# A change to a kernel

A Trainium2 kernel in raw Bass. Each change is traced through the code before it is run; then its result is given, and at the end why.

## The inputs

From the reference program:

~~~python
D_MODEL = 1024
BATCH = 1
SEQ = 256
DEPTH = 2
CHUNK = 64
N_MIXERS = 2
N_GLA_LAYERS = (DEPTH + 1) // 2
N_LRU_LAYERS = DEPTH // 2
EPS = 1e-6
GLA_HEADS = 4
GLA_DK = D_MODEL // 2 // GLA_HEADS
GLA_DV = D_MODEL // GLA_HEADS
GLA_QK = GLA_HEADS * GLA_DK
GLA_VD = GLA_HEADS * GLA_DV
GLA_GATE_RANK = 16
GLA_GATE_TAU = 16.0
GLA_IN = 2 * GLA_QK + 2 * GLA_VD + GLA_GATE_RANK
LRU_WIDTH = D_MODEL
LRU_BLOCKS = 4
LRU_BLOCK_W = LRU_WIDTH // LRU_BLOCKS
CONV_W = 4
LRU_C = 8.0
N_EXPERTS = 16
N_GROUPS = 4
EXPERTS_PER_GROUP = N_EXPERTS // N_GROUPS
TOP_K = 2
D_EXPERT = 512
DEPTH_2 = 1
GRID_W = 64
CTX_LEN = 256
CONV_W_2 = 3
M_HEADS = 4
M_HEAD_DIM = 128
M_WIDTH = M_HEADS * M_HEAD_DIM
M_CHUNK = 64
A_HEADS = 4
A_SUB_DIM = 64
A_V_DIM = 2 * A_SUB_DIM
A_WIDTH = A_HEADS * A_V_DIM
Q_BLOCK = 128
ROPE_BASE = 10000.0
ROPE_FREQS = A_SUB_DIM // 4
S_HEADS = 8
S_HEAD_DIM = 64
S_WIDTH = S_HEADS * S_HEAD_DIM
S_GROUPS = 2
S_STATE = 128
S_CHUNK = 64
D_FF = 2816
N_BRANCH = 3
N_MOD = 6
def setup_inputs(seed=0):
    out = dict(first_inputs(seed))
    for name, value in second_inputs(seed + 1).items():
        if name != "x":
            out[name + "_2"] = value
    return out
def setup_inputs(seed=0):
    import zlib
    import numpy as np
    out = dict(_drawn_inputs(seed))
    spreads = {}
    factors = {'lru_b_r': 8.0,
     'lru_b_i': 8.0,
     'norm1_g_2': 3.977,
     'norm2_g_2': 3.55,
     'm_conv_b_2': 64.0,
     'm_igate_b_2': 48.711,
     'm_norm_g_2': 8.0,
     'a_qnorm_g_2': 8.0,
     'a_knorm_g_2': 8.0,
     'a_lambda_2': 8.0,
     'a_subln_g_2': 8.0,
     's_conv_b_2': 8.0,
     's_d_2': 64.0,
     's_norm_g_2': 6.748}
    for name, (base, spread) in spreads.items():
        noise = np.random.default_rng([zlib.crc32(name.encode()), seed]).standard_normal(out[name].shape)
        drawn = base * np.exp(spread * noise) if base else spread * noise
        out[name] = __import__('jax').numpy.asarray(drawn.astype(out[name].dtype))
    for name, factor in factors.items():
        out[name] = (out[name] * factor).astype(out[name].dtype)
    return out
~~~

## The kernel

This version passes the check below. Parts that the changes do not touch are left out, as marked.

~~~python
import math
from contextlib import ExitStack
import numpy as np
import concourse.bass as bass
from concourse import mybir
F32 = mybir.dt.float32
F32R = mybir.dt.float32r
ALU = mybir.AluOpType
ACT = mybir.ActivationFunctionType
AX = mybir.AxisListType.X
P = 128
D = 1024
KT = D // P
# ... lines 14 to 89 left out
FRONT = (2, 3, 0, 1)
WITH_GLA_IN = {0: (0, 4), 1: (0, 5), 4: (0, 6), 5: (0, 7)}
BEFORE_GLA_OUT = [(0, i) for i in range(8, 12)]
WITH_ROUTER = [[(1, i) for i in range(4)], [(2, i) for i in range(4)]]
WITH_LRU_IN = {1: (1, 4), 3: (1, 5)}
# ... lines 95 to 100 stand in the diff
    [0, 128, 128, 1, 1, 4, 16, 16, 16, 16, 9, 128, 128, 256, 256, 128, 128, 192]).tolist()
# ... lines 102 to 105 left out
    half = np.arange(P) // SUB
# ... lines 107 to 150 left out
class Count:
    def __init__(self):
        self.at = {}
    def __call__(self, sem, by=1):
        self.at[sem.name] = self.at.get(sem.name, 0) + by
        return self.at[sem.name]
# ... lines 157 to 172 stand in the diff
    f_rows = "(k p) n -> p k n"
    def wide(w, col, kt=KT):
# ... lines 175 to 180 left out
    def plan():
        def mod(which, i):
# ... lines 183 to 193 left out
        for chunk in BEFORE_GLA_OUT[1:]:
# ... lines 195 to 197 left out
        for chunk in WITH_ROUTER[0]:
# ... lines 199 to 210 left out
        for chunk in BEFORE_LRU_OUT:
# ... lines 212 to 214 left out
        for chunk in WITH_ROUTER[1]:
# ... lines 216 to 218 left out
        for col, n in ((U_QK, 4), (U_V, 2), (U_AV, 2), (U_O, 2), (U_AK, 2)):
            for j in range(n):
                yield "u", wide(win, col + 256 * j)
        for j, chunk in enumerate(WITH_HEADS):
# ... lines 223 to 225 left out
        for col, n in ((U_XBC, 4), (U_MERGE, 12)):
            for j in range(n):
                yield "u", wide(win, col + 256 * j)
        for half in range(2):
# ... lines 230 to 250 left out
    with ExitStack() as ctx:
        def sb(name, shape):
            return ctx.enter_context(nc.sbuf_tensor(name, shape, F32))
        sems = {}
        def sem(name):
            if name not in sems:
                sems[name] = ctx.enter_context(nc.semaphore(name))
            return sems[name]
# ... lines 259 to 266 left out
        hh = sb("hh", [P, KT, TC])
        mods = sb("mods", [P, 4, 48])
# ... lines 269 to 275 stand in the diff
        inv = sb("inv", [P, 4, TC])
        w_lr = sb("w_lr", [P, KT, 16])
# ... lines 278 to 321 left out
        def again(at=0):
            used[0] = at
        ident, ones = con[:, C_ID:C_ID + P], con[:, C_ONE:C_ONE + P]
# ... lines 325 to 330 left out
        def col(name, j=0, n=1):
            return cols[:, COL[name] + j:COL[name] + j + n]
        banks = [ctx.enter_context(nc.psum_tensor(f"bank{i}", [P, 512], F32))[:, :] for i in range(8)]
        def unit_bank(n, kind, b):
            if kind == "gate":
                return banks[b]
            return banks[2 + b] if UNITS[n][0] == "full" else banks[1]
        def unit_view(n, kind, b):
# ... lines 339 to 348 stand in the diff
        again()
# ... lines 350 to 388 left out
        mod_row = room(2, 512)
# ... lines 390 to 421 left out
        a_st = cond_t[:, 0:16].rearrange("p (b n) -> p b n", b=2)
# ... lines 423 to 444 left out
        merged_low.append(room(4, T, of=work_rounded))
# ... lines 446 to 466 left out
        marks = {}
# ... lines 468 to 499 left out
        for hd in range(S_H):
# ... lines 501 to 532 left out
        def _(pe):
# ... lines 534 to 536 left out
            def weights(what, kt):
                g = slot[0]
                assert SLOTS[g][0] == what, (g, SLOTS[g][0], what)
                pe.wait_ge(landed[g % RING], 16 * (g // RING + 1))
                slot[0] += 1
                return ring[:, g % RING, :].rearrange("p (k n) -> p k n", k=kt)
            def free_slot(sem_, value, back=1):
                freed[slot[0] - back] = (sem_, value)
            def close(banks_, ins):
                ins.then_inc(banks_.ready, 1)
                banks_.step()
# ... lines 548 to 648 left out
            def input_turned(src, name):
                for pair in range(4):
                    ps = to_dve.fill(pe)
                    for k in range(2):
                        for t in range(TT):
                            ins = pe.transpose(ps[:, (2 * k + t) * P:(2 * k + t + 1) * P],
                                               src[:, t, (2 * pair + k) * P:(2 * pair + k + 1) * P], ident)
                    close(to_dve, ins)
# ... lines 657 to 663 stand in the diff
                        between()
# ... lines 665 to 678 stand in the diff
                for m in range(4):
                    ins = pe.transpose(ps[:, m * P:(m + 1) * P], mod_row[:, n % 2, m * P:(m + 1) * P], ident)
                close(to_dve, ins)
                marks["mod_turned", n] = to_dve.n
            def x_turned():
                pe.wait_ge(sem("first_rows"), 16 * len(first))
# ... lines 685 to 698 stand in the diff
            def residual_out(what, rhs, which, j):
# ... lines 700 to 707 left out
            def residual_split(which, j):
                n = IN_NTH[slot[0]]
                slot[0] += 1
                for m in range(2):
# ... lines 712 to 714 left out
                    for k in range(KT):
                        if j == 1 and m == 0 and k % 4 == 0:
                            pe.wait_ge(sem("y_low"), 2 * which + k // 4 + 1)
# ... lines 718 to 740 left out
            pe.wait_ge(to_act.taken, low_rank)
            for m in range(4):
                ps = to_dve.fill(pe)
                close(to_dve, pe.matmul(ps[:, 0:T], w_gate_up[:, m * P:(m + 1) * P], g_lr[0:16, :],
# ... lines 745 to 764 stand in the diff
# ... lines 765 to 772 left out
            pe.wait_ge(to_dve.taken, keys_in)
            pe.wait_ge(to_act.taken, values_in)
# ... lines 775 to 785 left out
            pe.wait_ge(to_dve.taken, states_in)
# ... lines 787 to 796 left out
            mod_chunk(*BEFORE_GLA_OUT[0])
# ... lines 798 to 814 stand in the diff
# ... lines 815 to 831 left out
# ... lines 832 to 843 stand in the diff
# ... lines 844 to 850 left out
# ... lines 851 to 856 stand in the diff
# ... lines 857 to 886 left out
                def pair_in(n, kind):
                    for half in range(2):
                        w = [whole_at((n, kind, half, r), 4) for r in range(2)]
# ... lines 890 to 896 stand in the diff
# ... lines 897 to 1008 left out
                for n, (what, _) in enumerate(UNITS):
# ... lines 1010 to 1044 left out
                    elif n == 1:
                        pe.wait_ge(to_dve.taken, to_dve.n)
# ... lines 1047 to 1062 left out
            norm_sum([sq[:, k, 0:T] for k in range(KT)], T, each=sem("sq_ready"))
# ... lines 1064 to 1075 stand in the diff
                    b = m // 2
# ... lines 1077 to 1084 left out
                marks["lru_gate", gate] = to_act.n
# ... lines 1086 to 1098 stand in the diff
                residual_split(1, j)
            experts(1)
            pe.wait_ge(sem("fold_ready"), 1)
            norm_sum([sq_mix[:, k, :] for k in range(KT)], T, each=sem("sq_ready"),
                     lhs=lambda k: sum_w[:, k:k + 1].to_broadcast([P, P]))
# ... lines 1104 to 1173 left out
            for hd in range(M_H):
                for d in range(2):
# ... lines 1176 to 1180 left out
                    mod_chunk(*WITH_HEADS[2 * hd + d])
# ... lines 1182 to 1188 stand in the diff
# ... lines 1189 to 1192 left out
                    close(to_dve, ins)
# ... lines 1194 to 1202 stand in the diff
            spare = [lambda: linear("u", to_act, h, T)] * 12
# ... lines 1204 to 1219 left out
            def a_values(hd):
                pe.wait_ge(to_act.taken, marks["a_pt", 2 * hd + 1])
# ... lines 1222 to 1247 left out
            for t in range(4):
                ps = to_act.fill(pe)
                for j in range(4):
                    ins = pe.transpose(ps[:, j * P:(j + 1) * P], s_x[:, j, t * P:(t + 1) * P], ident)
# ... lines 1252 to 1263 stand in the diff
                    pe.wait_ge(to_dve.taken, s_first + step + 1)
# ... lines 1265 to 1273 left out
            def s_values(step):
                if step == 0:
                    pe.wait_ge(sem("s_xd"), 8)
                    pe.wait_ge(to_dve.taken, s_first + 4)
# ... lines 1278 to 1280 left out
                for i in range(4):
                    for hd, d in ((step - 1, 1), (step, 0)):
                        if 0 <= hd < S_H:
# ... lines 1284 to 1286 left out
                            ins = pe.matmul(s_out_bank(hd)[rows, at], s_xd[:, d, st, hd * 64:(hd + 1) * 64],
                                            s_e[hd % 2][d][:, st, at], start=d == 0 and i == 0, stop=d == 1 and i == 3,
                                            skip_group_check=True)
# ... lines 1290 to 1334 left out
            for b in range(4):
                pe.matmul(banks[4 + b][:, :], f_zero[:, 0:P], f_zero[:, :], start=True, stop=False,
                          skip_group_check=True)
# ... lines 1338 to 1417 left out
                    sp.wait_ge(sem("act_tile_taken"), marks["out", half, t])
# ... lines 1419 to 1421 left out
        def _(act):
# ... lines 1423 to 1427 left out
            def take(dst, src=None, func=ACT.Identity, n=T, parts=P, done=None, **kw):
                ps = tiles.read(act)
                view = ps[0:parts, 0:n] if src is None else src(ps)
                act.activation(dst, view, func, **kw).then_inc(tiles.taken, 1)
                tiles.step()
                if done is not None:
                    act.wait_ge(tiles.taken, tiles.n)
# ... lines 1435 to 1470 left out
            def high_half_in(n, b):
# ... lines 1472 to 1478 left out
                act.activation(high_half(n, b), ring_half(n, b), ACT.Identity).then_inc(sem("half_high"), 1)
# ... lines 1480 to 1486 left out
            def in_high_halves(n):
                g = IN_SPLIT[n]
                act.wait_ge(landed[g % RING], 16 * (g // RING + 1))
                for b in range(2):
                    if n >= 2:
                        act.wait_ge(*in_high_used[n - 2, b])
# ... lines 1493 to 1499 stand in the diff
                    act.activation(out_part(0, which)[:, at, :], src[:, at, :], ACT.Identity).then_inc(sem("y_high"), 1)
                n = 12 + 3 * which
# ... lines 1502 to 1509 stand in the diff
                        in_high_halves(n + 2)
            for dst, src in early:
                act.dma_start(dst, src).then_inc(sem("conditions"), 16)
            act.dma_start(x_in, A["x"][0].rearrange("(t p) n -> p t n", p=P)).then_inc(sem("x_landed"), 16)
            for dst, src in first:
                act.dma_start(dst, src).then_inc(sem("first_rows"), 16)
# ... lines 1516 to 1518 left out
            act.wait_ge(sem("dve_tile_taken"), 1)
            a(act.activation(cond_t[:, :], cols[:, 0:24], ACT.Tanh, scale=0.5), sem("cond_tanh"))
            mods_taken = [0]
            def take_mod():
                n = mods_taken[0]
                mods_taken[0] += 1
# ... lines 1525 to 1530 stand in the diff
            act.activation(low_rank_parts[:, 0], w_lr[:, :, :], ACT.Identity).then_inc(sem("low_rank_high"), 1)
# ... lines 1532 to 1539 left out
# ... lines 1540 to 1546 stand in the diff
            a(act.activation(g_l, g_l, ACT.Ln, bias=one), sem("gla_log"))
# ... lines 1548 to 1554 stand in the diff
# ... lines 1555 to 1558 left out
            for j in range(4):
# ... lines 1560 to 1567 stand in the diff
# ... lines 1568 to 1570 left out
            for j in range(2, 6):
# ... lines 1572 to 1591 stand in the diff
                for i in range(4):
                    t, b = i // 2, i % 2
                    act.wait_ge(sem("dve_tile_ready"), marks["rows", layer, i])
                    act.activation(token_rows[:, 0, t, :, 64 * b:64 * b + 64].rearrange("p j f -> p f j"),
                                   marks["row_bank", layer, i].rearrange("p (f j) -> p f j", j=KT), ACT.Identity)\
# ... lines 1597 to 1604 stand in the diff
                def high(n, kind, half):
# ... lines 1606 to 1609 left out
                    elif i == 2:
                        act.wait_ge(sem("dve_tile_ready"), marks["gathered", layer])
# ... lines 1612 to 1640 left out
                    act.wait_ge(sem("dve_tile_taken"), marks["gathered", layer])
# ... lines 1642 to 1699 left out
# ... lines 1700 to 1707 stand in the diff
                for m in range(8):
                    take(dst[:, m, :], func=ACT.Tanh, scale=0.5, bias=misc[:, b + m:b + m + 1])
            act.wait_ge(sem("lru_log"), 1)
            a(act.activation(l_a, l_r, ACT.Exp))
# ... lines 1712 to 1718 stand in the diff
# ... lines 1719 to 1721 left out
# ... lines 1722 to 1733 stand in the diff
# ... lines 1734 to 1738 left out
            for k in range(KT):
                act.wait_ge(sem("h_ready"), c.now(sem("h_ready")) - KT + k + 1)
                act.activation(hb_high[:, k, :], hh[:, k, :], ACT.Identity).then_inc(sem("hb_high"), 1)
# ... lines 1742 to 1785 left out
            def m_exps(n):
                act.wait_ge(sem("dve_tile_taken"), marks["m_row", n])
                r = 32 * (n % 2) + n // 2
                for st in range(4):
                    e = m_e[:, n % 2, st, :]
                    act.activation(e, e, ACT.Exp, bias=col_c[:, st, r:r + 1]).then_inc(sem("m_exp"), 1)
# ... lines 1792 to 1794 left out
            for hd in range(M_H):
                for d in range(2):
# ... lines 1797 to 1808 stand in the diff
# ... lines 1809 to 1902 left out
        def _(dve):
            c = Count()
            tiles = dve_banks()
            def v(ins, done=s["dve_step"]):
                ins.then_inc(done, 1)
                dve.wait_ge(done, c(done))
            def tt(o, i0, i1, op, done=s["dve_step"]):
                v(dve.tensor_tensor(o, i0, i1, op), done)
            def ts(o, i0, s1, s2, op0, op1=None, done=s["dve_step"]):
                if op1 is None:
                    v(dve.tensor_scalar(o, i0, s1, None, op0), done)
                else:
                    v(dve.tensor_scalar(o, i0, s1, s2, op0, op1), done)
            def stt(o, i0, sc, i1, op0, op1, done=s["dve_step"]):
                v(dve.scalar_tensor_tensor(out=o, in0=i0, scalar=sc, in1=i1, op0=op0, op1=op1), done)
            def take():
                return tiles.read(dve)
            def took(ins):
                ins.then_inc(tiles.taken, 1)
                tiles.step()
                dve.wait_ge(tiles.taken, tiles.n)
# ... lines 1924 to 1929 left out
            mul, add, sub, mx = ALU.mult, ALU.add, ALU.subtract, ALU.max
# ... lines 1931 to 1934 left out
# ... lines 1935 to 1957 stand in the diff
            ps = take()
# ... lines 1959 to 1965 stand in the diff
# ... lines 1966 to 1973 left out
            def out_lows(which, src):
                for half in range(2):
                    dve.wait_ge(sem("y_high"), 2 * which + half + 1)
# ... lines 1977 to 1995 left out
# ... lines 1996 to 2002 stand in the diff
            in_low_halves(1)
            for j in range(4):
                ps = take()
                took(dve.tensor_scalar(g_z[:, j, :], ps[:, 0:T], col("gla_b_gate", j), None, add))
# ... lines 2007 to 2013 stand in the diff
# ... lines 2014 to 2019 left out
            for j in range(4):
# ... lines 2021 to 2035 stand in the diff
                took(dve.tensor_copy(g_kt[:, t, :], ps))
# ... lines 2037 to 2069 left out
            for half in range(2):
                at = slice(4 * half, 4 * half + 4)
# ... lines 2072 to 2081 stand in the diff
            def context_in():
# ... lines 2083 to 2090 left out
            def experts(layer):
# ... lines 2092 to 2094 left out
                dve.wait_ge(sem("act_tile_taken"), marks["scores", layer])
# ... lines 2096 to 2132 left out
                dve.wait_ge(sem("act_tile_taken"), marks["counts", layer])
# ... lines 2134 to 2157 left out
                def picks(first, last):
                    for t in range(TT):
                        to, of = pick[:, t, first:last], numbers[:, first:last]
                        ts(to, of, r_slot[:, 0, t:t + 1], None, ALU.is_equal)
# ... lines 2162 to 2169 stand in the diff
                    i = NTH[n, kind, half]
# ... lines 2171 to 2332 left out
            for j in range(8):
                dve.wait_ge(sem("act_tile_taken"), marks["lru_xb", j])
                ts(l_x[:, j, :], l_xb[:, j, 0:T], col("lru_conv_w", j), col("lru_conv_b", j), mul, add)
# ... lines 2336 to 2343 stand in the diff
                   done=sem("lru_log") if j == 7 else s["dve_step"])
            dve.wait_ge(sem("act_tile_taken"), marks["lru_gate", 1])
# ... lines 2346 to 2349 left out
            def cubic(half):
                dve.wait_ge(sem("act_tile_taken"), marks["lru_g", 2 * half])
# ... lines 2352 to 2362 left out
            stt(l_x, l_x, 0.5, l_m, mul, mul)
# ... lines 2364 to 2375 stand in the diff
            experts(1)
# ... lines 2377 to 2447 left out
                dve.wait_ge(sem("act_tile_taken"), marks["m_qk_in"] - 7 + j)
# ... lines 2449 to 2488 left out
                    dve.wait_ge(sem("act_tile_taken"), marks["a_q_in" if i else "a_k_in"])
# ... lines 2490 to 2522 left out
            for n in range(2 * M_H):
# ... lines 2524 to 2527 left out
                if n + 1 < 2 * M_H:
# ... lines 2529 to 2535 stand in the diff
                if n + 1 < 2 * M_H:
# ... lines 2537 to 2540 left out
            l4 = lam_p.rearrange("p (a b) -> p a b", a=4)
# ... lines 2542 to 2548 stand in the diff
            tt(misc[:, 44:45], misc[:, 43:44], misc[:, 42:43], sub)
            ts(misc[:, 44:45], misc[:, 44:45], -LAM_INIT, None, add)
            def a_most(n):
# ... lines 2552 to 2558 stand in the diff
# ... lines 2559 to 2566 left out
            def s_conv(j):
                dve.wait_ge(sem("act_tile_taken"), marks["s_in", j])
# ... lines 2569 to 2571 left out
            for hd in range(A_H):
                for t in range(TT):
                    n = 2 * hd + t
                    if n + 1 < 2 * A_H:
                        if n:
                            dve.wait_ge(sem("act_tile_ready"), marks["a_pt", n - 1])
# ... lines 2578 to 2580 left out
                    dve.wait_ge(sem("act_tile_taken"), marks["a_exp", n])
# ... lines 2582 to 2631 left out
            dve.wait_ge(sem("act_tile_taken"), marks["s_xt"])
# ... lines 2633 to 2670 left out
                            dve.wait_ge(sem("act_tile_taken"), marks["merge"])
# ... lines 2672 to 2703 left out
                    dve.wait_ge(sem("act_tile_taken"), marks["ff"] + 4 * i + j + 1)
# ... lines 2705 to 2748 left out
~~~

## The check

Each version is built for the chip and then run in the instruction-level simulator with its race detector on. The run must end, and the outputs must be finite and agree with the reference within bounds. A version can fail by a data race, a semaphore race, a deadlock, NaN or inf, wrong values, a read of memory that it has not written, or a refusal by the build. The simulator fills memory that was never written with NaN and refuses most reads of bytes that still belong to an earlier tile.

## Change 1, to the kernel above

~~~diff
--- before.py
+++ after.py
@@ -95,6 +95,8 @@
 WITH_LRU_GATE = [(1, i) for i in range(6, 9)]
 BEFORE_LRU_OUT = [(1, i) for i in range(9, 12)]
 WITH_HEADS = [(2, i) for i in range(4, 12)]
+GROUPS_OF_MODS = [(0, 4, 8), (1, 0, 4), (1, 4, 8), (2, 0, 4), (2, 4, 8)]
+SHARED = 8
 A_ORDER = (4, 5, 6, 7, 0, 1, 2, 3)
 SLOT = 2048
 C_ID, C_ONE, C_SGN, C_EPS, C_IOTA, C_TRI, C_RANGE, C_BACK, C_BASE, C_SLOT, C_BLK, C_ROT, C_COS, C_SIN, C_FWD, C_BWD, C_SEL, C_END = np.cumsum(
@@ -157,16 +159,32 @@
     def now(self, sem):
         return self.at.get(sem.name, 0)
 class Banks:
-    def __init__(self, banks, ready, taken):
+    def __init__(self, banks, ready, taken, turns):
         self.banks, self.ready, self.taken, self.n = banks, ready, taken, 0
+        self.turns, self.open = turns, len(banks)
+    def following(self):
+        b = self.turns[-1] + 1 if self.turns else 0
+        return b if b < self.open else 0
+    def free(self, pe, b):
+        filled = [n for n, at in enumerate(self.turns) if at == b]
+        if filled:
+            pe.wait_ge(self.taken, filled[-1] + 1)
+    def hold(self, pe):
+        self.open = len(self.banks) - 1
+        self.free(pe, self.open)
+        return self.banks[self.open]
+    def release(self):
+        self.open = len(self.banks)
     def fill(self, pe, ahead=0):
         n = self.n + ahead
-        if n >= len(self.banks):
-            pe.wait_ge(self.taken, n - len(self.banks) + 1)
-        return self.banks[n % len(self.banks)]
+        if n == len(self.turns):
+            b = self.following()
+            self.free(pe, b)
+            self.turns.append(b)
+        return self.banks[self.turns[n]]
     def read(self, eng):
         eng.wait_ge(self.ready, self.n + 1)
-        return self.banks[self.n % len(self.banks)]
+        return self.banks[self.turns[self.n]]
     def step(self):
         self.n += 1
 def build(nc, A, out):
@@ -269,7 +287,7 @@
         gains = sb("gains", [P, 6, KT])
         cond = sb("cond", [P, 24])
         cond_t = sb("cond_t", [P, 24])
-        cond_two = sb("cond_two", [P, KT, 2, 16])
+        cond_apart = sb("cond_apart", [P, KT, SHARED - 1 + 32])
         lnt = sb("lnt", [P, TC])
         with nc.sbuf_tensor("inv_rounded", [P, 4, TC], F32R) as inv_rounded:
             pass
@@ -339,10 +357,11 @@
             if UNITS[n][0] == "few":
                 return unit_bank(n, kind, b)[:, 0:P]
             return unit_bank(n, kind, b).rearrange("p (a n) -> p a n", a=2)
+        act_turns, dve_turns = [], []
         def act_banks():
-            return Banks(banks[:4], sem("act_tile_ready"), sem("act_tile_taken"))
+            return Banks(banks[:4], sem("act_tile_ready"), sem("act_tile_taken"), act_turns)
         def dve_banks():
-            return Banks(banks[4:], sem("dve_tile_ready"), sem("dve_tile_taken"))
+            return Banks(banks[4:], sem("dve_tile_ready"), sem("dve_tile_taken"), dve_turns)
         rows_from = ROOM - 1024 - ROW_TILES * P
         again(rows_from)
         prow = room(ROW_TILES, P)
@@ -657,7 +676,7 @@
                     marks[name, pair] = to_dve.n
             pe.wait_ge(sem("cond_ready"), 1)
             mods_done = [0]
-            def mod_chunk(which, i, between=None):
+            def front_chunk(which, i, between=None):
                 ps = to_act.fill(pe)
                 for half in range(2):
                     if half and between is not None:
@@ -665,14 +684,42 @@
                     w = weights("mod", 4)
                     for j in range(4):
                         k = 4 * half + j
-                        lhs = (cond_two[:, k].rearrange("p v r -> p (v r)") if which == 2
-                               else cond[:, k:k + 1].to_broadcast([P, 32]))
-                        ins = pe.matmul(ps[32 * j:32 * j + 32, :], lhs, w[:, j, :], start=half == 0, stop=half == 1)
+                        ins = pe.matmul(ps[32 * j:32 * j + 32, :], cond[:, k:k + 1].to_broadcast([P, 32]), w[:, j, :],
+                                        start=half == 0, stop=half == 1)
                 close(to_act, ins)
                 free_slot(to_act.ready, to_act.n, back=2)
                 free_slot(to_act.ready, to_act.n)
                 marks["mod_row", mods_done[0]] = to_act.n
                 mods_done[0] += 1
+            group, nth, holder = [0], [0], [None, None]
+            def mod_chunk(which, i):
+                layer, first_chunk, n_chunks = GROUPS_OF_MODS[group[0]]
+                n = nth[0]
+                assert (which, i) == (layer, first_chunk + n)
+                if n == 0:
+                    holder[:] = (to_act if n_chunks == 4 else to_dve), None
+                    holder[1] = holder[0].hold(pe)
+                for half in range(2):
+                    w = weights("mod", 4)
+                    for j in range(4):
+                        lhs = cond_apart[:, 4 * half + j, SHARED - 1 - n:SHARED - 1 - n + 32]
+                        ins = pe.matmul(holder[1][32 * j:32 * j + 32, :], lhs, w[:, j, :], start=n == half == 0,
+                                        stop=half == 1 and n == n_chunks - 1, skip_group_check=True)
+                    ins.then_inc(sem("mod_used"), 1)
+                    free_slot(sem("mod_used"), c(sem("mod_used")))
+                nth[0] += 1
+            def mods_turned():
+                assert nth[0] == GROUPS_OF_MODS[group[0]][2]
+                group[0] += 1
+                nth[0] = 0
+                pe.wait_ge(sem("mods_copied"), group[0])
+                holder[0].release()
+                ps = to_dve.fill(pe)
+                for m in range(4):
+                    ins = pe.transpose(ps[:, m * P:(m + 1) * P], mod_row[:, (group[0] - 1) % 2, m * P:(m + 1) * P], ident)
+                close(to_dve, ins)
+                marks["mod_turned", 3 + group[0]] = to_dve.n
+                marks["mods_summed", group[0]] = c.now(sem("mod_used"))
             def mod_turn(n):
                 pe.wait_ge(to_act.taken, marks["mod_row", n])
                 ps = to_dve.fill(pe)
@@ -685,14 +732,15 @@
                 rows_turned(0, 1)
                 pe.wait_ge(sem("x_landed"), 16)
                 input_turned(x_in, "x_turned")
-            mod_chunk(0, FRONT[0], between=x_turned)
-            mod_chunk(0, FRONT[1])
+            front_chunk(0, FRONT[0], between=x_turned)
+            front_chunk(0, FRONT[1])
             mod_turn(0)
             norm_sum([sq[:, k, 0:T] for k in range(KT)], T, each=sem("sq_ready"))
             mod_turn(1)
-            mod_chunk(0, FRONT[2])
-            mod_chunk(0, FRONT[3], between=lambda: mod_turn(2))
+            front_chunk(0, FRONT[2])
+            front_chunk(0, FRONT[3], between=lambda: mod_turn(2))
             mod_turn(3)
+            pe.wait_ge(sem("cond_apart"), 1)
             h = lambda k: hh[:, k, T:TC]
             token = lambda k, t: hh[:, k, t * P:(t + 1) * P]
             hb = lambda k: hh[:, k, :]
@@ -745,20 +793,16 @@
                                         start=True, stop=True))
             mod_chunk(*WITH_GLA_IN[0])
             in_linear(to_act, gla_parts)
-            mod_turn(4)
             mod_chunk(*WITH_GLA_IN[1])
             in_linear(to_act, gla_parts)
-            mod_turn(5)
             in_linear(to_act, gla_parts)
             pe.wait_ge(sem("ctx_landed"), 16)
             input_turned(c_in, "ctx_turned")
             in_by_token(to_act, gla_parts)
             mod_chunk(*WITH_GLA_IN[4])
             in_by_token(to_act, gla_parts)
-            mod_turn(6)
             mod_chunk(*WITH_GLA_IN[5])
             in_by_token(to_act, gla_parts)
-            mod_turn(7)
             in_by_token(to_act, gla_parts)
             values_in = to_act.n
             pe.wait_ge(sem("gla_kdec"), 1)
@@ -798,17 +842,15 @@
             for hd in range(GLA_H):
                 norm_sum([sq[:, j, 0:T] for j in (2 * hd, 2 * hd + 1)], T)
             in_linear(to_act, gla_parts)
-            for i, chunk in enumerate(BEFORE_GLA_OUT[1:]):
+            for chunk in BEFORE_GLA_OUT[1:]:
                 mod_chunk(*chunk)
-                mod_turn(8 + i)
-            mod_turn(11)
+            mods_turned()
             pe.wait_ge(sem("gla_y"), 2)
             residual_out("gla_out", lambda k: g_o[:, k, :], 0, 0)
             for j in range(1, 4):
                 residual_split(0, j)
             def experts(layer):
                 norm_sum([sq[:, k, 0:T] for k in range(KT)], T, each=sem("sq_ready"))
-                mod0 = (12, 24)[layer]
                 mod_chunk(*WITH_ROUTER[layer][0])
                 mod_chunk(*WITH_ROUTER[layer][1])
                 scores = [to_act.fill(pe), to_act.fill(pe, 1)]
@@ -832,12 +874,9 @@
                 ps = to_act.fill(pe)
                 pe.matmul(ps[:, 0:32], fwd, r_rank, start=True, stop=True)
                 close(to_act, pe.matmul(ps[:, 32:64], ones, r_rank, start=True, stop=True))
-                mod_turn(mod0)
-                mod_turn(mod0 + 1)
                 mod_chunk(*WITH_ROUTER[layer][2])
                 mod_chunk(*WITH_ROUTER[layer][3])
-                mod_turn(mod0 + 2)
-                mod_turn(mod0 + 3)
+                mods_turned()
                 def gather(to, j, at):
                     ps = to.fill(pe)
                     for o in range(2):
@@ -851,6 +890,7 @@
                 first_in = to_act.n
                 for j in range(KT):
                     gather(to_act, j, PAIRED)
+                bank_zero = max(j for j in range(KT) if act_turns[first_in + j] == 0)
                 base, lows0 = len(USED) * layer, len(MOE_SPLIT) * layer
                 tiles0, splits0 = TILES_BEFORE[-1] * layer, SPLIT_BEFORE[-1] * layer
                 plain0, ys0, puts0 = PLAIN_BEFORE[-1] * layer, Y_BEFORE[-1] * layer, len(PUT_UNITS) * layer
@@ -890,7 +930,7 @@
                         for j in range(4):
                             k = 4 * half + j
                             if n == 0 and kind == "gate":
-                                pe.wait_ge(to_act.taken, first_in + max(k, KT - 1 - (first_in + KT - 1) % 4) + 1)
+                                pe.wait_ge(to_act.taken, first_in + max(k, bank_zero) + 1)
                             for r in range(2):
                                 at = UNITS[n][1] * P + 64 * r
                                 ins = pe.matmul(unit_bank(n, kind, 0)[64 * r:64 * r + 64, :], x_pair[:, k, at:at + 64],
@@ -1064,12 +1104,9 @@
             for j in range(4):
                 linear("lru_in", to_act, h, T, first=j == 0)
                 marks["lru_xb", 2 * j], marks["lru_xb", 2 * j + 1] = to_act.n - 1, to_act.n
-                if j == 2:
-                    mod_turn(16)
                 if j in WITH_LRU_IN:
                     mod_chunk(*WITH_LRU_IN[j])
             linear("lru_in", to_act, h, T)
-            mod_turn(17)
             for gate in range(2):
                 w = weights("lru_gate", 8)
                 for m in range(8):
@@ -1086,13 +1123,10 @@
             for j, chunk in enumerate(WITH_LRU_GATE):
                 linear("lru_in", to_act, h, T)
                 marks["lru_g", j] = to_act.n
-                if j:
-                    mod_turn(17 + j)
                 mod_chunk(*chunk)
-            for i, chunk in enumerate(BEFORE_LRU_OUT):
+            for chunk in BEFORE_LRU_OUT:
                 mod_chunk(*chunk)
-                mod_turn(20 + i)
-            mod_turn(23)
+            mods_turned()
             pe.wait_ge(sem("lru_y"), 2)
             residual_out("lru_out", lambda k: l_h[:, k, :], 1, 0)
             for j in range(1, 4):
@@ -1182,7 +1216,6 @@
                     a_sum(2 * hd + d)
                     if hd or d:
                         a_turn(2 * hd + d - 1)
-                        mod_turn(28 + 2 * hd + d - 1)
                     pe.wait_ge(sem("m_w"), c(sem("m_w")))
                     ps = to_dve.fill(pe)
                     for st in range(4):
@@ -1194,9 +1227,9 @@
                     if hd and d == 0:
                         norm_sum([m_rc[:, 2, :]], T)
             a_turn(7)
-            mod_turn(35)
             half_linear(hb, TC, 0)
             marks["s_in", 0] = to_act.n
+            mods_turned()
             norm_sum([m_rc[:, 2, :]], T)
             pe.wait_ge(to_act.taken, to_act.n)
             pe.wait_ge(sem("a_rotated"), 8)
@@ -1252,12 +1285,11 @@
                 close(to_act, ins)
             def s_products(g):
                 products(lambda st: s_x[:, 4 + g, st * P:(st + 1) * P], s_x[:, 6 + g, T:TC])
-            s_first = to_dve.n
-            marks["s_first"] = s_first
+            s_first, s_turn = to_dve.n, to_dve.following()
             def s_row_bank(step):
-                return banks[4 + (s_first + step % 2) % 4]
+                return banks[4 + (s_turn + step % 2) % 4]
             def s_out_bank(hd):
-                return banks[4 + (s_first + 2 + hd // 2 % 2) % 4]
+                return banks[4 + (s_turn + 2 + hd // 2 % 2) % 4]
             marks["s_row_bank"], marks["s_out_bank"] = s_row_bank, s_out_bank
             def s_rows(step):
                 if step < 2:
@@ -1493,7 +1525,7 @@
                     act.activation(in_high_half(n, b), in_ring_half(n, b), ACT.Identity).then_inc(sem("in_half_high"), 1)
             residual_in = lambda which: lambda k: (sem("dve_tile_taken"), marks["residual", which, k])
             put_taken = lambda layer: lambda k: (sem("put_taken"), 4 * layer + k // 2 + 1)
-            def out_highs(which, src, ready, chunks=()):
+            def out_highs(which, src, ready):
                 for half in range(2):
                     act.wait_ge(ready, half + 1)
                     at = slice(4 * half, 4 * half + 4)
@@ -1502,8 +1534,6 @@
                 in_high_halves(n)
                 in_high_halves(n + 1)
                 for k in range(KT):
-                    if k // 2 in chunks and k % 2 == 0:
-                        take_mod()
                     act.wait_ge(*residual_in(which)(k))
                     act.activation(sq[:, k, 0:T], x[:, k, :], ACT.Square).then_inc(sem("sq_ready"), 1)
                     if k == 3:
@@ -1525,6 +1555,14 @@
                 if n >= 2:
                     act.wait_ge(sem("dve_tile_ready"), marks["mod_turned", n - 2])
                 take(mod_row[:, n % 2, :], n=512)
+            groups_taken = [0]
+            def take_mods():
+                n = groups_taken[0]
+                groups_taken[0] += 1
+                act.wait_ge(sem("dve_tile_ready"), marks["mod_turned", 2 + n])
+                act.wait_ge(sem("mod_used"), marks["mods_summed", n + 1])
+                bank = banks[3 if GROUPS_OF_MODS[n][2] == 4 else 7]
+                act.activation(mod_row[:, n % 2, :], bank[:, :], ACT.Identity).then_inc(sem("mods_copied"), 1)
             take_mod()
             squares(lambda k: sq[:, k, 0:T], lambda k: (sem("dve_tile_taken"), marks["x_turned", k // 2]))
             act.wait_ge(sem("low_rank_w"), 16)
@@ -1540,7 +1578,6 @@
             for j in range(2):
                 take(g_q[:, j, :], scale=float(P) ** -0.5)
             in_high_halves(2)
-            take_mod()
             log_tables()
             act.wait_ge(sem("gla_neg"), 1)
             a(act.activation(g_l, g_l, ACT.Exp))
@@ -1548,7 +1585,6 @@
             for j in range(2, 4):
                 take(g_q[:, j, :], scale=float(P) ** -0.5)
             in_high_halves(3)
-            take_mod()
             for j in range(4):
                 take(g_k[:, j, :], done=j == 3 or None)
                 if j % 2:
@@ -1560,8 +1596,6 @@
                 for t in range(TT):
                     take(g_v[:, t, j * 256:(j + 1) * 256])
                 in_high_halves(6 + j)
-                if j < 2:
-                    take_mod()
             act.wait_ge(sem("dve_tile_taken"), marks["ctx_turned", 3])
             act.activation(sq[:, :, T:TC], hh[:, :, 0:T], ACT.Square).then_inc(s["norm_sq"], 1)
             for j in range(2):
@@ -1572,20 +1606,16 @@
                 take(g_g[:, j, :], done=j == 5 or None)
                 if j == 3:
                     in_high_halves(11)
-            take_mod()
             inverses(GLA_H, GLA_DV)
             a(act.activation(sq[:, 0:4, T:TC], g_g[:, 0:4, :], ACT.Tanh, scale=0.5), sem("gla_tanh"))
             for j in range(6, 8):
                 take(g_g[:, j, :], done=j == 7 or None)
             a(act.activation(sq[:, 4:8, T:TC], g_g[:, 4:8, :], ACT.Tanh, scale=0.5), sem("gla_tanh"))
-            for j in range(3):
-                take_mod()
+            take_mods()
             out_highs(0, g_o, sem("gla_y"))
             def experts(layer):
                 inverse(D)
                 shift_in(mods[:, layer, 24:32])
-                take_mod()
-                take_mod()
                 for t in range(TT):
                     take(r_s[:, 16 * t:16 * t + 16], n=16, func=ACT.Tanh, scale=0.5, done=True)
                 marks["scores", layer] = tiles.n
@@ -1597,8 +1627,7 @@
                         .then_inc(sem("rows_high"), 1)
                 take(r_cnt, n=64, done=True)
                 marks["counts", layer] = tiles.n
-                take_mod()
-                take_mod()
+                take_mods()
                 base, tiles0 = len(USED) * layer, TILES_BEFORE[-1] * layer
                 def used(n, kind, half):
                     return sem("parts_used"), base + USED_AT[n, kind, half] + 1
@@ -1700,8 +1729,6 @@
             a(act.activation(misc[:, 8:16], misc[:, 16:24], ACT.Exp), sem("lru_z"))
             for j in range(8):
                 take(l_xb[:, j, 3:3 + T])
-                if j in (3, 7):
-                    take_mod()
             for j in range(2):
                 take(l_g[:, j, :])
             for dst, b in ((l_r, 24), (l_i, 32)):
@@ -1712,7 +1739,6 @@
             a(act.activation(l_m, l_r, ACT.Tanh, scale=-1.0), sem("lru_am"))
             for j in range(2, 4):
                 take(l_g[:, j, :])
-            take_mod()
             act.wait_ge(sem("lru_m2"), 1)
             a(act.activation(l_m, l_m, ACT.Sqrt), sem("lru_mult"))
             def gelu_tanh(half):
@@ -1722,12 +1748,8 @@
             gelu_tanh(0)
             for j in range(4, 8):
                 take(l_g[:, j, :])
-                if j == 5:
-                    take_mod()
-            take_mod()
             gelu_tanh(1)
-            for j in range(3):
-                take_mod()
+            take_mods()
             out_highs(1, l_h, sem("lru_y"))
             experts(1)
             log_tables()
@@ -1797,12 +1819,12 @@
                     if 2 * hd + d + 1 < 2 * M_H:
                         m_floor(2 * hd + d + 1)
                     take((a_q, s_z)[hd // 2][:, 2 * (hd % 2) + d, :])
-                    take_mod()
                     inverse(SUB, TC if hd < 2 else T, load=False)
                     if 2 * hd + d + 1 < 2 * M_H:
                         m_exps(2 * hd + d + 1)
                     if hd and d == 0:
                         inverse(P, load=False)
+            take_mods()
             act.wait_ge(sem("s_pad"), 1)
             take(s_pad[:, 0, :, 1:257], src=lambda ps: ps.rearrange("p (s t) -> p s t", s=2))
             inverse(P, load=False)
@@ -1935,23 +1957,34 @@
             took(dve.tensor_copy(cols[:, 0:24], ps[:, 0:24]))
             dve.wait_ge(sem("cond_tanh"), 1)
             stt(cond[:, :], cond_t[:, :], 1.0, cols[:, 0:24], add, mul)
-            ts(cond[:, :], cond[:, :], 0.5, None, mul)
-            v(dve.tensor_copy(cond_two.rearrange("p k v r -> p v k r"),
-                              cond[:, 8:24].rearrange("p (v k) -> p v k", v=2).unsqueeze(3).to_broadcast([P, 2, KT, 16])),
-              sem("cond_ready"))
+            ts(cond[:, :], cond[:, :], 0.5, None, mul, done=sem("cond_ready"))
+            v(dve.memset(cond_apart[:, :, :], 0.0))
+            v(dve.tensor_copy(cond_apart[:, :, SHARED - 1:3 * SHARED:SHARED], cond.rearrange("p (v k) -> p k v", v=3)),
+              sem("cond_apart"))
             def input_turned(dst):
                 for pair in range(4):
                     ps = take()
                     took(dve.tensor_copy(dst[:, 2 * pair:2 * pair + 2, :], ps.rearrange("p (k t) -> p k t", k=2)))
-            def take_mod(which, i):
+            def take_mod(i):
                 ps = take()
                 at = slice(4 * i, 4 * i + 4)
-                parts_of = ps.rearrange("p (m j r) -> p m r j", m=4, j=4)
+                took(dve.tensor_reduce(mods[:, 0, at], ps.rearrange("p (m j r) -> p m r j", m=4, j=4)[:, :, 0, :], AX, add))
+                tt(mods[:, 0, at], mods[:, 0, at], col("ada_b", 4 * i, 4), add)
+            groups_taken = [0]
+            def take_mods():
+                which, i, n = GROUPS_OF_MODS[groups_taken[0]]
+                groups_taken[0] += 1
+                ps = take()
+                at = slice(4 * i, 4 * i + 4 * n)
+                parts_of = ps.rearrange("p (m j r) -> p r m j", m=4, j=4)
+                into = lambda layer: mods[:, layer, at].rearrange("p (r m) -> p r m", m=4)
                 if which == 2:
-                    v(dve.tensor_reduce(mods[:, 3, at], parts_of[:, :, 16, :], AX, add))
-                took(dve.tensor_reduce(mods[:, which, at], parts_of[:, :, 0, :], AX, add))
+                    v(dve.tensor_reduce(into(2), parts_of[:, SHARED:SHARED + n], AX, add))
+                    took(dve.tensor_reduce(into(3), parts_of[:, 2 * SHARED:2 * SHARED + n], AX, add))
+                else:
+                    took(dve.tensor_reduce(into(which), parts_of[:, 0:n], AX, add))
                 for layer in (which,) if which < 2 else (2, 3):
-                    bias = col("b_mod_2", 4 * i, 4) if which == 2 else col("ada_b", 48 * which + 4 * i, 4)
+                    bias = col("b_mod_2", 4 * i, 4 * n) if which == 2 else col("ada_b", 48 * which + 4 * i, 4 * n)
                     tt(mods[:, layer, at], mods[:, layer, at], bias, add)
             def gain(i, layer, at, g):
                 stt(gains[:, i, :], mods[:, layer, at:at + 8], 1.0, g, add, mul)
@@ -1959,7 +1992,7 @@
             took(dve.tensor_copy(cols[:, 24:P], ps[:, 24:P]))
             input_turned(x[:, :, :])
             for i in FRONT[:2]:
-                take_mod(0, i)
+                take_mod(i)
             gain(0, 0, 8, col("norm_mix_g", 0, 8))
             def norm(gain):
                 i = inverse()[:, 0:T]
@@ -1996,7 +2029,7 @@
             dve.wait_ge(sem("low_rank_high"), 1)
             tt(low_rank_parts[:, 1], w_lr[:, :, :], low_rank_parts[:, 0].bitcast(F32), sub, done=sem("low_rank_parts"))
             for i in FRONT[2:]:
-                take_mod(0, i)
+                take_mod(i)
                 dve.sem_inc(sem("first_shift"), 1)
             low_in(gla_h, mods[:, 0, 0:8], 0)
             in_low_halves(0)
@@ -2007,7 +2040,6 @@
             stt(g_l, g_z, -1.0, g_z, mul, ALU.min, done=sem("gla_neg"))
             ts(g_z, g_z, 0.0, None, ALU.min)
             in_low_halves(2)
-            take_mod(*WITH_GLA_IN[0])
             dve.wait_ge(sem("gla_log"), 1)
             tt(g_z, g_z, g_l, sub)
             in_low_halves(3)
@@ -2021,15 +2053,12 @@
                 lc = g_l[:, j, :].rearrange("p (n t) -> p n t", n=CHUNKS)
                 tt(lc, lc, g_gam[:, j, :].unsqueeze(2).to_broadcast([P, CHUNKS, 64]), sub,
                    done=sem("gla_rest") if j == 3 else s["dve_step"])
-            take_mod(*WITH_GLA_IN[1])
             in_low_halves(5)
             input_turned(hh[:, :, 0:T])
             dve.wait_ge(sem("gla_decay"), 1)
             tt(g_z, g_k, g_l, mul, done=sem("gla_kdec"))
             in_low_halves(6)
-            take_mod(*WITH_GLA_IN[4])
             in_low_halves(7)
-            take_mod(*WITH_GLA_IN[5])
             in_low_halves(8)
             for t in range(TT):
                 ps = take()
@@ -2072,10 +2101,7 @@
                 dve.wait_ge(sem("gla_tanh"), half + 1)
                 stt(g_g[:, at, :], sq[:, at, T:TC], 1.0, g_g[:, at, :], add, mul)
                 stt(g_o[:, at, :], g_o[:, at, :], 0.5, g_g[:, at, :], mul, mul, done=sem("gla_y"))
-                if half == 0:
-                    take_mod(*BEFORE_GLA_OUT[0])
-            for chunk in BEFORE_GLA_OUT[1:]:
-                take_mod(*chunk)
+            take_mods()
             out_lows(0, g_o)
             residual(mods[:, 0, 16:24], after={3: 14}, then=in_low_halves)
             gain(1, 0, 32, col("norm_ffn_g", 0, 8))
@@ -2162,8 +2188,7 @@
                         stt(to, of, r_slot[:, 1, t:t + 1], to.bitcast(F32), ALU.is_equal, add,
                             done=sem("picked") if t == TT - 1 else s["dve_step"])
                 picks(PAIRED, PLACES)
-                for chunk in WITH_ROUTER[layer]:
-                    take_mod(*chunk)
+                take_mods()
                 base, tiles0 = len(USED) * layer, TILES_BEFORE[-1] * layer
                 lows0, splits0 = len(MOE_SPLIT) * layer, SPLIT_BEFORE[-1] * layer
                 def low(n, kind, half):
@@ -2336,8 +2361,6 @@
                 for tap in range(1, 4):
                     stt(l_x[:, j, :], l_xb[:, j, tap:tap + T], col("lru_conv_w", 8 * tap + j), l_x[:, j, :], mul, add,
                         done=sem("lru_conv") if tap == 3 else s["dve_step"])
-            for chunk in (WITH_LRU_IN[1], WITH_LRU_IN[3]):
-                take_mod(*chunk)
             dve.wait_ge(sem("act_tile_taken"), marks["lru_gate", 0])
             for j in range(8):
                 ts(l_r[:, j, :], l_r[:, j, :], 1.0, s8[:, j:j + 1], add, mul,
@@ -2364,12 +2387,9 @@
             for j in range(8):
                 v(dve.tensor_tensor_scan(l_h[:, j, :], l_a[:, j, :], l_x[:, j, :], 0.0, mul, add))
             gated(0)
-            take_mod(*WITH_LRU_GATE[0])
             cubic(1)
-            take_mod(*WITH_LRU_GATE[1])
             gated(1)
-            for chunk in [WITH_LRU_GATE[2]] + BEFORE_LRU_OUT:
-                take_mod(*chunk)
+            take_mods()
             out_lows(1, l_h)
             residual(mods[:, 1, 16:24], after={3: 17}, then=in_low_halves)
             gain(3, 1, 32, col("norm_ffn_g", 8, 8))
@@ -2529,7 +2549,6 @@
                     m_exponents(n + 1)
                 if n:
                     a_rotate(n - 1)
-                    take_mod(*WITH_HEADS[n - 1])
                 if n > 1 and n % 2:
                     m_out(n // 2 - 1)
                 a_scale(n)
@@ -2542,7 +2561,7 @@
             tt(l4[:, 0:4:2, :], l4[:, 0:4:2, :], l4[:, 1:4:2, :], mul)
             v(dve.tensor_reduce(misc[:, 40:42], l4[:, 0:4:2, :], AX, add), sem("a_lam"))
             a_rotate(7)
-            take_mod(*WITH_HEADS[7])
+            take_mods()
             m_out(3)
             gain(5, 2, 32, col("norm2_g_2", 0, 8))
             dve.wait_ge(sem("a_lam_exp"), 1)
@@ -2552,7 +2571,7 @@
                 for sub_ in range(2):
                     m = 2 * n + sub_
                     dve.wait_ge(sem("act_tile_ready"), marks["a_score", m])
-                    v(dve.tensor_reduce(a_st[:, n % 2, sub_:sub_ + 1], banks[(marks["a_score", m] - 1) % 4][:, :], AX, mx))
+                    v(dve.tensor_reduce(a_st[:, n % 2, sub_:sub_ + 1], banks[act_turns[marks["a_score", m] - 1]][:, :], AX, mx))
                     ts(a_st[:, n % 2, 2 + sub_:3 + sub_], a_st[:, n % 2, sub_:sub_ + 1], -(SUB ** -0.5), None, mul,
                        done=sem("a_max"))
             def a_out():
~~~

### Trace

1. Hunks in order.
   - Constants: adds `GROUPS_OF_MODS` and `SHARED = 8`.
   - `Banks`: replaces modulo indexing with a shared `turns` list, and adds `hold`, `release` and `free`.
   - Buffers: `cond_two` becomes `cond_apart` [P, 8, 39].
   - Bank makers: `act_turns` and `dve_turns` are passed in.
   - PE: `front_chunk` for four chunks; `mod_chunk` accumulates a group in bank 3 or 7, counted by `mod_used`; `mods_turned` transposes once per group. The old `mod_turn` calls go, `bank_zero` is new, and the S banks come from `s_turn`.
   - ACT: `take_mods` copies bank 3 or 7 into `mod_row`, counted by `mods_copied`. 32 `take_mod` calls go.
   - DVE: builds `cond_apart`, gets a grouped `take_mods`, and `a_most` indexes `act_turns`.

2. Group bookkeeping. `assert (which, i) == (layer, first_chunk + n)` is run by hand.
   - GLA issues (0,4), (0,5), (0,6), (0,7), then `BEFORE_GLA_OUT` (0,8)..(0,11): 8, as (0, 4, 8) says.
   - Router 0 issues (1,0..3): 4.
   - LRU issues (1,4), (1,5), (1,6..8), (1,9..11): 8.
   - Router 1 issues (2,0..3): 4. Heads issue (2,4..11): 8.
   - `mods_turned` follows each last chunk, so both asserts hold.

3. Arithmetic of `cond_apart`. The copy goes to columns `SHARED - 1:3 * SHARED:SHARED`, that is 7, 15, 23, with v = 0, 1, 2 of `cond`. The other columns come from the memset.
   - For chunk n the slice is 7-n to 39-n. n=0 gives 7..39 and n=7 gives 0..32, both inside 39.
   - Column 7 lands at row n, 15 at 8+n, 23 at 16+n. For n=3 those are rows 3, 11, 19; the other rows add zero.
   - Rows of different chunks in one quadrant never mix, and all 32 rows are written.

4. Do the accumulation flags lose a sum? `start=n == half == 0` is true only when n and half are both 0, once for each j, and each j writes its own quadrant 32j. The Trainium skill's PSUM page says a first matmul clears has-written bits over the bank and the quadrants written. So the four starts do not clear one another, and later matmuls add. No other fill may use that bank while it is held, by `return b if b < self.open else 0`.

5. DVE reduction. The transposed tile is `"p (m j r) -> p r m j"` with r = 32, summed over j into `"p (r m)"`.
   - Chunk r, block m goes to column 4*i + 4*r + m, which is where the old per-chunk code put it.
   - Layers 0 and 1 read rows 0..n-1 (v=0). Layer 2 reads from row 8 (v=1) and layer 3 from row 16 (v=2). The old `cond[:, 8:24]` split had the same assignment.
   - Only one input is in PSUM and it is fp32. The bias spans 4*n columns.

6. Could a held bank be overwritten or read early? `hold` calls `free`, which waits for the last fill of that bank to be taken. ACT copies after `mod_used` reaches `mods_summed`: 16, 24, 40, 48, 64. These are exact, since no later chunk is issued before the mark. PE waits `mods_copied` before `release()`. If the next fill lands on the same bank 7, that wait has already ordered it after the copy. `banks[3 if ... == 4 else 7]` matches `to_act` for four chunks and `to_dve` for eight.

7. `mod_row` reuse. `take_mods` n waits `mod_turned` 2+n.
   - n=0 rewrites row 0, last used by front turn 2. n=1 rewrites row 1, last used by front turn 3.
   - n=2 waits mark 4, which is group 1 (row 0). n=4 waits mark 6, group 3 (row 0).
   - PE reads `(group[0] - 1) % 2`, the same row.

8. Fill order. `scores = [to_act.fill(pe), to_act.fill(pe, 1)]` appends n, then n+1. A later re-read of an existing turn returns the recorded bank. The PE body is built first, since its marks are used elsewhere, so readers find a full list. ACT lost 8+4+8+4+8 = 32 takes and PE lost 32 fills, leaving four of each.

9. Is there a deadlock at the first hold?
   - Just before (0,4), PE fills four gate tiles, so one sits in bank 7. PE then waits for DVE to take it, after `in_low_halves(1)`.
   - ACT takes `g_q` 0 and 1 before the place of the old first `take_mod`, so one `in_linear` precedes the gate. Input 1 is then three slots after input 0, past two mod slots.
   - Its landing needs only a slot before those mods if the ring has three or more. RING is left out. `free_slot(..., back=2)` kept two mod slots pending together.
   - No printed line closes a cycle.

10. Three DVE banks during GLA. `input_turned(c_in, ...)` makes four fills, so the fourth waits for DVE's first take, behind `in_low_halves(5)`. That needs ACT's high halves 5, issued after `g_k` 3, and that tile comes from an `in_linear` already issued. The double buffer needs input 3 used, also already issued. So the fourth fill gets through. `g_kt` is then taken in order; the state fills are left out.

11. The heads hold bank 7 as well. One turn per head step was removed with one bank, so the distance is about the same. ACT's `take_mods` stands after the loop and before `s_pad`; PE's `half_linear` only fills `to_act`. DVE's `take_mods` follows `a_rotate(7)`, matching `a_turn(7)` and then `mods_turned`. Both sides agree. In LRU, `cubic(1)` and `gated(1)` come before DVE's take, and ACT's `gelu_tanh(1)` comes before the copy, so nothing waits backwards.

12. Later readers of late modulations. `mods[:, 0, 16:24]` is read by `residual` after `take_mods`. ACT's `shift_in(mods[:, layer, 24:32])` follows squares that wait on the residual takes, and DVE issued those after it had waited for the mods writes. `gain(5, 2, 32, ...)` is after the last group. No read is ahead of its writer.

13. Weight slots. Each half frees its slot on its last matmul. The skill's TensorE page states that matmuls complete in program order, so the three earlier reads are done.

14. Fixed-bank formulas. `bank_zero` takes the last of eight gathers on bank 0, and eight consecutive turns over four banks always include it. `s_row_bank` starts from `to_dve.following()` after the release, so it matches the next fills. `a_most` uses the recorded turn. `marks["s_first"]` is dropped; a reader in left-out lines cannot be seen.

15. Start-up. PE waits `cond_apart` 1 after the front chunks; `v` orders the memset before the copy; front chunks read `cond` after `cond_ready`. The buffer grows 256 to 312 floats, 224 bytes a partition.

16. Weighing. No fault was followed to a failure. The remaining risk is a slot cycle or a bank assumption in left-out lines. The riskiest new access is ACT's copy of bank 7, closed by `act.wait_ge(sem("mod_used"), marks["mods_summed", n + 1])` and, for reuse, `pe.wait_ge(sem("mods_copied"), group[0])`. The forecast is that the version passes.

Verdict before the run: it passes the check (chance of passing: 82 in 100).

### Result

The version passed the check. It also gave the right result on a Trainium2 chip.

## Why change 1 passed

A near version failed with a data race:

~~~text
PsumBankConflict: PSUM bank conflict (core 0): DVE READ(bank2) and the earlier PE WRITE(bank2) both use PSUM bank 2, partitions 0-31, and nothing orders them: the earlier instruction is PE instruction #5469 and engine DVE is only synchronized with PE instructions through #5466.
Prior Instruction I-6531 :  PE Matmult wait:S[act_tile_taken]>=158 out=[dt.float32@bank2_set:[[512, 128], [1, 512]]] in=[dt.float32@work_set+1843232:[[28440, 64], [1, 512]], dt.float32@work_set+1842336:[[28440, 64], [1, 128]]] start_tensor_calc=True stop_tensor_calc=True tile_size=(64, 128) tile_position=(64, 0)  update:S[act_tile_ready]++1
[cut]
~~~

From that version to this one:

~~~diff
--- before.py
+++ after.py
@@ -2572,5 +2572,5 @@
                     m = 2 * n + sub_
                     dve.wait_ge(sem("act_tile_ready"), marks["a_score", m])
-                    v(dve.tensor_reduce(a_st[:, n % 2, sub_:sub_ + 1], banks[(marks["a_score", m] - 1) % 4][:, :], AX, mx))
+                    v(dve.tensor_reduce(a_st[:, n % 2, sub_:sub_ + 1], banks[act_turns[marks["a_score", m] - 1]][:, :], AX, mx))
                     ts(a_st[:, n % 2, 2 + sub_:3 + sub_], a_st[:, n % 2, sub_:sub_ + 1], -(SUB ** -0.5), None, mul,
                        done=sem("a_max"))
~~~

The place most easily broken is a reader that works out a PSUM bank from a tile's number. The earlier kernel placed tile n in `n % len(self.banks)`. Now `hold` sets `self.open = len(self.banks) - 1`, and `following` skips the last bank. `GROUPS_OF_MODS` has two four-chunk groups, which hold bank 3 of the ACT set, so after them a tile's bank need not be its number modulo 4.

`a_most` reads scores directly, after a wait for `marks["a_score", m]`. `banks[act_turns[marks["a_score", m] - 1]]` looks up the bank that `fill` recorded.

The near version kept `(marks["a_score", m] - 1) % 4`, and that line is its only difference. Its message shows a DVE read and a PE write of bank 2, partitions 0-31, with DVE synchronized through PE #5466 and the write being #5469. The DVE instruction is cut, so `a_most` as reader is likely. The write waits for `act_tile_taken` 158, so with four open banks it is likely tile 161, whose modulo is 1 although it sits in bank 2. Three instructions earlier is likely tile 158, whose modulo is 2: the old formula would read the bank being refilled.

The PSUM page gives the rule: two engines on one bank and quadrant must be ordered. In the earlier kernel `fill` used the same modulo, which protected the old reader.

The trace in hindsight. The forecast was right. Step 14 closes the deciding point, but only with "`a_most` uses the recorded turn". It never shows that the ACT turns leave the modulo after a hold of bank 3. Step 16 instead ranks ACT's copy of bank 7 as the riskiest access, while the near version broke at the score reader. 

Steps 8, 9, 10, 11 and 14 lean partly on left-out lines: PE's build order, RING, the state fills, the distance in the heads and any reader of `marks["s_first"]`. For this version the pass settles that the program builds and ends in the simulator and gives no race or wrong value there. The separate chip run gave the right result.

To carry over. When a change lets a rotating set of PSUM banks skip one, check each reader that derives a bank from a tile number modulo the set's size; it must use the bank that the writer used, in `a_most` the one that the fill recorded.
